# A change to a kernel

A Trainium2 kernel in Tile for eight cores. Each change is traced through the code before it is run; then its result is given, and at the end why.

## The inputs

From the reference program:

~~~python
D_MODEL = 1024
BATCH = 1
SEQ = 256
DEPTH = 1
POOL_WINDOWS = (2, 4, 8, 16)
POOL_GROUPS = 4
POOL_GC = 64
POOL_W = POOL_GROUPS * POOL_GC
M_HEADS = 4
M_DH = 64
M_W = M_HEADS * M_DH
M_CONV = 4
M_CHUNK = 128
A_HEADS = 8
A_DH = 64
A_W = A_HEADS * A_DH
MOBA_BLOCK = 256
MOBA_TOPK = 3
Q_BLOCK = 128
MIX_W = POOL_W + M_W + A_W
OFF_MQK = POOL_W
OFF_MV = OFF_MQK + 2 * M_W
OFF_MO = OFF_MV + M_W
OFF_MI = OFF_MO + M_W
OFF_MF = OFF_MI + M_HEADS
OFF_A = OFF_MF + M_HEADS
IN_W = OFF_A + 3 * A_W
D_FF = 2816
FFN_CONV = 3
EPS = 1e-6
kernel_name = 'hybrid_pool_mlstm_moba_convffn'
_drawn_inputs = setup_float32
def setup_float32(seed: int = 0) -> dict:
    key = jax.random.key(0)
    ks = jax.random.split(key, 18)
    nrm = jax.random.normal
    f32 = jnp.float32
    return {
        'x': nrm(ks[0], (BATCH, SEQ, D_MODEL), f32),
        'ln1_g': 1.0 + 0.02 * nrm(ks[1], (DEPTH, D_MODEL), f32),
        'w_in': nrm(ks[2], (DEPTH, D_MODEL, IN_W), f32) * D_MODEL ** -0.5,
        'pool_w': nrm(ks[3], (DEPTH, POOL_GROUPS, POOL_GC, POOL_GC), f32) * POOL_GC ** -0.5,
        'pool_scale': 1.0 + 0.1 * nrm(ks[4], (DEPTH, POOL_W), f32),
        'm_conv': nrm(ks[5], (DEPTH, M_CONV, 2 * M_W), f32) * M_CONV ** -0.5,
        'm_b_i': 0.1 * nrm(ks[6], (DEPTH, M_HEADS), f32),
        'm_b_f': jnp.linspace(3.0, 6.0, M_HEADS, dtype=f32)[None, :] + 0.01 * nrm(ks[7], (DEPTH, M_HEADS), f32),
        'm_norm_g': 1.0 + 0.02 * nrm(ks[8], (DEPTH, M_W), f32),
        'a_q_g': 1.0 + 0.02 * nrm(ks[9], (DEPTH, A_DH), f32),
        'a_k_g': 1.0 + 0.02 * nrm(ks[10], (DEPTH, A_DH), f32),
        'w_out': nrm(ks[11], (DEPTH, MIX_W, D_MODEL), f32) * MIX_W ** -0.5,
        'ln2_g': 1.0 + 0.02 * nrm(ks[12], (DEPTH, D_MODEL), f32),
        'w_up': nrm(ks[13], (DEPTH, D_MODEL, 2 * D_FF), f32) * D_MODEL ** -0.5,
        'ffn_conv': nrm(ks[14], (DEPTH, FFN_CONV, 2 * D_FF), f32) * FFN_CONV ** -0.5,
        'w_down': nrm(ks[15], (DEPTH, D_FF, D_MODEL), f32) * D_FF ** -0.5,
    }
def setup_float32(seed=0):
    import zlib
    import numpy as np
    out = dict(_drawn_inputs(seed))
    spreads = {}
    factors = {'ln1_g': 3.854,
     'm_b_i': 195.212,
     'm_norm_g': 29.081,
     'a_q_g': 8.0,
     'a_k_g': 8.0,
     'ln2_g': 4.284}
    for name, (base, spread) in spreads.items():
        noise = np.random.default_rng([zlib.crc32(name.encode()), seed]).standard_normal(out[name].shape)
        drawn = base * np.exp(spread * noise) if base else spread * noise
        out[name] = __import__('jax').numpy.asarray(drawn.astype(out[name].dtype))
    for name, factor in factors.items():
        out[name] = (out[name] * factor).astype(out[name].dtype)
    return out
def setup_inputs():
    return {k: jnp.asarray(v).astype(jnp.bfloat16) for k, v in setup_float32(0).items()}
~~~

## The kernel

This version passes the check below.

~~~python
import numpy as np
import ml_dtypes
import concourse.bass as bass
from concourse import mybir
dt = mybir.dt
F32, BF, F32R = dt.float32, dt.bfloat16, dt.float32r
AF = mybir.ActivationFunctionType
OP = mybir.AluOpType
AX = mybir.AxisListType
ALL = ("core_a", "core_b", "hbm")
EPS = 1e-6
NEG = -1e30
WARM1, WARM2, WARM3 = 4, 3, 5
GROUPS = [list(range(8))]
def input_shard_spec():
    return {"w_out": (None, None, ALL), "w_down": (None, ALL, None)}
def _consts():
    i = np.arange(128)
    ident = np.eye(128)
    upper = (i[:, None] <= i[None, :]).astype(np.float32)
    mask_e = np.where(i[:, None] <= i[None, :], 0.0, NEG)
    mask_l = np.where(i[None, :] <= i[:, None], 0.0, NEG)
    return np.concatenate([ident, -upper, -mask_e, mask_l], axis=1).astype(ml_dtypes.bfloat16)
def _pool_mats():
    out = np.zeros((4, 128, 384), np.float32)
    for g, w in enumerate((2, 4, 8, 16)):
        a = np.zeros((256, 256), np.float32)
        for t in range(256):
            lo = max(t + 1 - w, 0)
            a[t, lo:t + 1] = 1.0 / (t + 1 - lo)
            a[t, t] -= 1.0
        out[g, :, 0:256] = a[:, 0:128].T
        out[g, :, 256:384] = a[128:256, 128:256].T
    return out.reshape(512, 384).astype(ml_dtypes.bfloat16)
def kernel(tc, ins, outs):
    nc = tc.nc
    with tc.sbuf_pool(name="sb", bufs=1) as sb, tc.psum_pool(name="ps", bufs=1) as ps:
        with tc.manual_schedule():
            _emit(nc, tc, sb, ps, ins, outs[0])
def _emit(nc, tc, sb, ps, ins, out):
    x, w_in, w_up = ins["x"][0], ins["w_in"][0], ins["w_up"][0]
    cb_dram = nc.inline_tensor(_consts(), name="cb_const")
    pm_dram = nc.inline_tensor(_pool_mats(), name="pm_const")
    V, A, T, G = nc.vector, nc.scalar, nc.tensor, nc.gpsimd
    def S(shape, dtype, name):
        return sb.tile(shape, dtype, name=name)
    def P(shape, dtype, name, bank):
        return ps.tile(shape, dtype, name=name, tag="b%d" % bank)
    mix_all = [S([128, 8, 128], BF, "mix_all%d" % t) for t in range(2)]
    x1_all = [S([128, 8, 128], BF, "x1_all%d" % t) for t in range(2)]
    ssq_all = [S([128, 8, 1], F32, "ssq_all%d" % t) for t in range(2)]
    a2a_in = [S([128, 8, 128], BF, "a2a_in%d" % t) for t in range(2)]
    fin = [S([128, 8, 128], BF, "fin%d" % t) for t in range(2)]
    xs = S([128, 2, 1024], BF, "xs")
    cb = S([128, 512], BF, "cb")
    rowa = S([8, 128], BF, "rowa")
    rowb = S([6, 128], BF, "rowb")
    rowc = S([3, 128], BF, "rowc")
    frow = S([64, 352], BF, "frow")
    wg = S([128, 8, 8], BF, "wg")
    wqk = S([128, 8, 128], BF, "wqk")
    wm = S([128, 8, 128], BF, "wm")
    wv = S([128, 8, 224], BF, "wv")
    b8 = S([128, 8], BF, "b8")
    pw = S([64, 32], BF, "pw")
    pm = S([128, 384], BF, "pm")
    xo = S([128, 2, 128], BF, "xo")
    V.memset(rowb[:], 0.0)
    V.memset(rowc[:], 0.0)
    nc.sync.dma_start(out=xs[:, 0], in_=x[0:128, :])
    nc.sync.dma_start(out=cb[:, 0:128], in_=cb_dram[:, 0:128])
    nc.sync.dma_start(out=xs[:, 1], in_=x[128:256, :])
    A.preload_act_table_set("natural_log_exp_and_others")
    ap = A.partition_id()
    ah = ap // 2
    A.dma_start(out=wm[:, :, 0:64], in_=w_in[:, bass.ds(ah * 64 + 256, 64)].rearrange("(k p) d -> p k d", p=128))
    A.dma_start(out=wm[:, :, 64:128], in_=w_in[:, bass.ds(ah * 64 + 512, 64)].rearrange("(k p) d -> p k d", p=128))
    nc.sync.dma_start(out=wg[:], in_=w_in[:, 1280:1288].rearrange("(k p) d -> p k d", p=128))
    sp = nc.sync.partition_id()
    sh = sp // 2
    def wload(dst, off, n):
        nc.sync.dma_start(out=dst, in_=w_in[:, bass.ds(off, n)].rearrange("(k p) d -> p k d", p=128))
    nc.sync.dma_start(out=rowb[0:4, :].rearrange("j (a d) -> j a d", a=2),
                      in_=ins["m_conv"][0].rearrange("j (a d) -> j a d", a=2)[:, :, bass.ds(sh * 64, 64)])
    wload(wqk[:, :, 0:64], sp * 64 + 1288, 64)
    wload(wqk[:, :, 64:128], sp * 64 + 1800, 64)
    wload(wv[:, :, 64:128], sh * 64 + 768, 64)
    wload(wv[:, :, 0:64], sp * 64 + 2312, 64)
    wload(wv[:, :, 128:192], sh * 64, 64)
    wload(wv[:, :, 192:224], sp * 32 + 1024, 32)
    G.dma_start(out=rowa[:], in_=ins["ln1_g"][0].rearrange("(k p) -> k p", p=128))
    G.dma_start(out=cb[:, 128:512], in_=cb_dram[:, 128:512])
    G.dma_start(out=rowb[4:5, 0:64], in_=ins["a_q_g"][:, :])
    G.dma_start(out=rowb[5:6, 0:64], in_=ins["a_k_g"][:, :])
    G.dma_start(out=b8[:, 0:4], in_=ins["m_b_i"][:, :].to_broadcast([128, 4]))
    G.dma_start(out=b8[:, 4:8], in_=ins["m_b_f"][:, :].to_broadcast([128, 4]))
    G.memset(frow[:], 0.0)
    gp = G.partition_id()
    gh = gp // 2
    fc = ins["ffn_conv"][0]
    G.dma_start(out=frow[0:3, :], in_=fc[:, bass.ds(gp * 352, 352)])
    G.dma_start(out=frow[32:35, :], in_=fc[:, bass.ds(gp * 352 + 2816, 352)])
    G.dma_start(out=rowc[0:1, 0:32], in_=ins["pool_scale"][:, bass.ds(gp * 32, 32)])
    G.dma_start(out=rowc[1:2, 0:32], in_=ins["m_norm_g"][:, bass.ds(gp * 32, 32)])
    G.dma_start(out=rowc[2:3, :], in_=ins["ln2_g"][:, bass.ds(gp * 128, 128)])
    G.dma_start(out=pm[:], in_=pm_dram[bass.ds(gh * 128, 128), :])
    G.dma_start(out=pw[:], in_=ins["pool_w"][0].rearrange("g c d -> (g c) d")[bass.ds(gh * 64, 64), bass.ds((gp % 2) * 32, 32)])
    G.dma_start(out=xo[:], in_=x[:, bass.ds(gp * 128, 128)].rearrange("(t p) d -> p t d", p=128))
    wo = S([128, 8, 128], BF, "wo")
    wod = ins["w_out"][0]
    nc.sync.dma_start(out=wo[0:64], in_=wod[512:1024].rearrange("(r p) d -> p r d", p=64))
    nc.sync.dma_start(out=wo[64:96], in_=wod[0:256].rearrange("(r p) d -> p r d", p=32))
    nc.sync.dma_start(out=wo[96:128], in_=wod[256:512].rearrange("(r p) d -> p r d", p=32))
    wu = S([128, 8, 2, 352], BF, "wu")
    for a in range(2):
        nc.sync.dma_start(out=wu[:, :, a, :], in_=w_up[:, bass.ds(sp * 352 + 2816 * a, 352)].rearrange("(k p) d -> p k d", p=128))
    wd = S([128, 3, 1024], BF, "wd")
    nc.sync.dma_start(out=wd[:, 0:2], in_=ins["w_down"][0][0:256].rearrange("(k p) d -> p k d", p=128))
    nc.sync.dma_start(out=wd[0:96, 2], in_=ins["w_down"][0][256:352])
    ones_b = S([128, 512], BF, "ones_b")
    nones = S([128, 128], F32, "nones")
    zpad = S([128, 259], BF, "zpad")
    vz = S([128, 2, 193], BF, "vz")
    zer = S([128, 128], F32, "zer")
    epsc = S([128, 1], F32, "epsc")
    us = S([128, 3, 2, 258], BF, "us")
    V.memset(ones_b[:], 1.0)
    V.memset(nones[:], -1.0)
    V.memset(zpad[:, 0:3], 0.0)
    V.memset(vz[:, :, 128:129], 1.0)
    V.memset(zer[:], 0.0)
    V.memset(us[:, :, :, 0:2], 0.0)
    V.memset(epsc[:], EPS)
    lneps = S([128, 1], F32, "lneps")
    V.memset(lneps[:], float(np.log(EPS)))
    vp = V.partition_id()
    vh = vp // 2
    vo = (vp % 2) * 32
    dmy = P([128, 512], F32, "dmy", 7)
    def dummy(n, w=512):
        for _ in range(n):
            T.matmul(dmy[:, 0:w], ones_b[:, 0:128], ones_b[:, 0:w], start=True, stop=True)
    I_b, mE, mL = cb[:, 0:128], cb[:, 256:384], cb[:, 384:512]
    cf = S([128, 256], F32, "cf")
    I_f, nU_f = cf[:, 0:128], cf[:, 128:256]
    def rsqrt(dst, src, scale=1.0, bias=0.0):
        A.activation(dst, src, AF.Ln, scale=scale, bias=bias)
        A.activation(dst, dst, AF.Exp, scale=-0.5)
    cc_cm = tc.collective(replica_groups=GROUPS, shared_outs=[b[:] for b in mix_all + x1_all + ssq_all + a2a_in + fin], sems=10)
    cc = cc_cm.__enter__()
    s_mix, s_x1, s_a2a, s_fin, s_ssq = [cc.sems[2 * i:2 * i + 2] for i in range(5)]
    dummy(4)
    ssx = S([128, 2], F32, "ssx")
    junk = S([128, 1024], BF, "junk")
    junk2 = S([128, 2], F32, "junk2")
    pxT = [P([128, 4, 128], BF, "pxT%d" % i, (0, 1, 2, 6)[i]) for i in range(4)]
    pxT4 = P([128, 2, 128], BF, "pxT4", 4)
    xT = S([128, 2, 8, 128], BF, "xT")
    cola = S([128, 8], F32, "cola")
    colb = S([128, 6], F32, "colb")
    colc = S([128, 3], F32, "colc")
    fcol = S([128, 3, 64], F32, "fcol")
    Ir = S([128, 128], F32R, "Ir")
    ptra = P([128, 8], BF, "ptra", 5)
    V.tensor_copy(cf[:, 0:128], cb[:, 0:128])
    V.tensor_copy(Ir[:], cb[:, 0:128])
    for t in range(2):
        for k in range(8):
            dst = pxT4[:, k - 6] if t == 1 and k >= 6 else pxT[2 * t + k // 4][:, k % 4]
            T.transpose(dst, xs[:, t, k * 128:k * 128 + 128], I_b)
            if t == 0 and k == 3:
                T.transpose(ptra[:], rowa[:], I_b[0:8, 0:8])
                V.tensor_copy(cola[:], ptra[:])
        A.activation(junk[:], xs[:, t], AF.Square, accum_out=ssx[:, t:t + 1])
        for h in range(2):
            n = 2 if t == 1 and h == 1 else 4
            V.tensor_tensor(xT[:, t, 4 * h:4 * h + n], pxT[2 * t + h][:, 0:n],
                            cola[:, 4 * h:4 * h + n].unsqueeze(2).to_broadcast([128, n, 128]), OP.mult)
    r = S([128, 2], F32R, "r")
    A.activation(junk2[:], ssx[:], AF.Ln, scale=1.0 / 1024, bias=epsc[:])
    A.activation(xT[:, 1, 6], pxT4[:, 0], AF.Copy, scale=cola[:, 6:7])
    A.activation(xT[:, 1, 7], pxT4[:, 1], AF.Copy, scale=cola[:, 7:8])
    A.activation(r[:], junk2[:], AF.Exp, scale=-0.5)
    ptrb = P([128, 6], BF, "ptrb", 5)
    T.transpose(ptrb[:], rowb[:], I_b[0:6, 0:6])
    V.tensor_copy(colb[:], ptrb[:])
    diag = S([128, 4, 128], BF, "diag")
    for j in range(1):
        V.tensor_scalar(diag[:, j], I_b, colb[:, j:j + 1], None, OP.mult)
    pg = P([128, 2, 8], F32, "pg", 3)
    for t in range(2):
        for k in range(8):
            T.matmul(pg[:, t], xT[:, t, k], wg[:, k], start=k == 0, stop=k == 7)
    prbc = P([128, 256], F32, "prbc", 6)
    for t in range(2):
        T.matmul(prbc[:, t * 128:t * 128 + 128], r[:, t:t + 1].to_broadcast([128, 128]), Ir[:], start=True, stop=True)
    rbc = S([128, 256], F32, "rbc")
    A.copy(rbc[:], prbc[:])
    gz = S([128, 2, 2], F32, "gz")
    V.tensor_tensor(gz[:].unsqueeze(3), pg[:].rearrange("p t (a h) -> p t a h", a=2)[:, :, :, bass.ds(vh, 1)],
                    r[:].bitcast(F32).unsqueeze(2).unsqueeze(3).to_broadcast([128, 2, 2, 1]), OP.mult)
    V.tensor_copy(cf[:, 128:256], cb[:, 128:256])
    V.tensor_tensor(gz[:].unsqueeze(3), gz[:].unsqueeze(3),
                    b8[:].rearrange("p (a h) -> p a h", a=2)[:, :, bass.ds(vh, 1)].unsqueeze(1).to_broadcast([128, 2, 2, 1]), OP.add)
    gi, gf = gz[:, :, 0], gz[:, :, 1]
    for j in range(1, 2):
        V.tensor_scalar(diag[:, j], I_b, colb[:, j:j + 1], None, OP.mult)
    gqk = S([64, 1], F32, "gqk")
    V.tensor_scalar(gqk[:], colb[0:64, 4:5], colb[0:64, 5:6], 0.125, OP.mult, OP.mult)
    tl = S([128, 2], F32, "tl")
    V.scalar_tensor_tensor(tl[:], gf, -1.0, gf, OP.mult, OP.min)
    for j in range(2, 4):
        V.tensor_scalar(diag[:, j], I_b, colb[:, j:j + 1], None, OP.mult)
    A.activation(tl[:], tl[:], AF.Exp)
    A.activation(tl[:], tl[:], AF.Ln, bias=1.0)
    pzT = P([128, 256], F32, "pzT", 0)
    for k in range(8):
        T.matmul(pzT[:], wm[:, k], xT[:, :, k], start=k == 0, stop=k == 7)
    lf = S([128, 2], F32, "lf")
    V.scalar_tensor_tensor(lf[:], gf, 0.0, tl[:], OP.min, OP.subtract)
    V.tensor_tensor(zpad[:, 3:259], pzT[:], rbc[:], OP.mult)
    rf = r[:].bitcast(F32)
    epsv = S([128, 2], F32, "epsv")
    eps64 = S([128, 2], BF, "eps64")
    negr = S([128, 2], F32, "negr")
    V.tensor_scalar(epsv[:], ssx[:], EPS / 1024, EPS * EPS, OP.mult, OP.add)
    V.tensor_scalar(eps64[:], ssx[:], EPS / 16, 64 * EPS * EPS, OP.mult, OP.add)
    V.tensor_scalar(negr[:], rf, -1.0, None, OP.mult)
    pqk = P([128, 256], F32, "pqk", 2)
    pgc = P([128, 2], F32, "pgc", 3)
    for k in range(8):
        T.matmul(pqk[:], wqk[:, k], xT[:, :, k], start=k == 0, stop=k == 7)
        if k == 2:
            T.matmul(pgc[:], nU_f, lf[:], start=True, stop=False, skip_group_check=True)
            T.matmul(pgc[:, 1:2], nones[:], lf[:, 0:1], start=False, stop=True, skip_group_check=True)
    ng = S([128, 2], F32, "ng")
    acol = S([128, 2], F32, "acol")
    V.tensor_tensor(acol[:], gi, pgc[:], OP.add)
    V.tensor_copy(ng[:], pgc[:])
    pc = P([128, 256], F32, "pc", 6)
    for j in range(4):
        T.matmul(pc[:], diag[:, j], zpad[:, j:j + 256], start=j == 0, stop=j == 3)
    sqk = S([128, 256], BF, "sqk")
    A.activation(sqk[:], pqk[:], AF.Square)
    qT = S([64, 256], F32R, "qT")
    kT = S([64, 256], F32R, "kT")
    A.activation(qT[:], pqk[0:64], AF.Copy, scale=gqk[:])
    ec = S([128, 256], F32, "ec")
    A.activation(ec[:], pc[:], AF.Exp, scale=-1.0)
    pab = [P([128, 128], F32, "pab%d" % t, (5, 0)[t]) for t in range(2)]
    for t in range(2):
        T.matmul(pab[t][:], acol[:, t:t + 1].to_broadcast([128, 128]), I_f, start=True, stop=True)
    M = S([128, 256], F32, "M")
    V.tensor_tensor_scan(M[:, 0:128], zer[:], pab[0][:], 0.0, OP.max, OP.max)
    V.tensor_tensor_scan(M[:, 128:256], zer[:], pab[1][:], M[:, 127:128], OP.max, OP.max)
    fd = S([128, 18, 128], BF, "fd")
    def taps(eng, aj, ms):
        for m in ms:
            mc = 96 if m == 2 else 128
            for a, j in aj:
                eng.tensor_scalar(fd[0:mc, a * 9 + j * 3 + m, 0:mc], I_b[0:mc, 0:mc], fcol[0:mc, m, 32 * a + j:32 * a + j + 1], None, OP.mult)
    AJ = [(a, j) for a in range(2) for j in range(3)]
    pz = P([128, 2, 128], F32, "pz", 4)
    pz2 = P([128, 2, 96], F32, "pz2", 7)
    def proj(dst, lo, hi, ts):
        for t in ts:
            for k in range(8):
                T.matmul(dst[:, t], xT[:, t, k], wv[:, k, lo:hi], start=k == 0, stop=k == 7)
    psk = P([128, 260], F32, "psk", 1)
    for t in range(2):
        T.matmul(psk[64:128, t * 128:t * 128 + 128], eps64[:, t:t + 1].to_broadcast([128, 64]), I_b, start=True, stop=False)
        T.matmul(psk[64:128, t * 128:t * 128 + 128], ones_b[64:128, 0:64], sqk[64:128, t * 128:t * 128 + 128], start=False, stop=True)
    for t in range(2):
        T.matmul(psk[:, 256 + t:257 + t], sqk[0:64, t * 128:t * 128 + 128], ones_b[0:64, 0:1], start=True, stop=True)
    proj(pz, 0, 128, [0])
    pmc = P([128, 2], F32, "pmc", 3)
    for t in range(2):
        T.matmul(pmc[:, t:t + 1], M[0:1, t * 128:t * 128 + 128], nones[0:1, 0:1], start=True, stop=True)
    proj(pz, 0, 128, [1])
    pfr = P([128, 3, 64], BF, "pfr", 5)
    for m in range(3):
        mc = 96 if m == 2 else 128
        T.transpose(pfr[0:mc, m], frow[:, m * 128:m * 128 + mc], I_b[0:64, 0:64])
    ptrc = P([128, 3], BF, "ptrc", 7)
    T.transpose(ptrc[:], rowc[:], I_b[0:3, 0:3])
    rk = S([128, 256], F32, "rk")
    A.activation(ec[:], ec[:], AF.Ln, bias=1.0)
    A.activation(ec[:], ec[:], AF.Exp, scale=-1.0)
    rsqrt(rk[64:128], psk[64:128, 0:256], 1.0 / 64)
    E = S([128, 3, 128], F32, "E")
    G.tensor_scalar(E[:, 1], M[:, 128:256], acol[:, 0:1], 0.0, OP.subtract, OP.max)
    V.scalar_tensor_tensor(E[:, 0], M[:, 0:128], acol[:, 0:1], mE, OP.subtract, OP.max)
    mq = S([64, 256], BF, "mq")
    mk = S([64, 256], BF, "mk")
    V.tensor_tensor(mq[:], pc[0:64], ec[0:64], OP.mult)
    V.scalar_tensor_tensor(mk[:], pc[64:128], 0.125, ec[64:128], OP.mult, OP.mult)
    rq = S([128, 2], F32, "rq")
    V.scalar_tensor_tensor(rq[:], psk[:, 256:258], 1.0 / 64, epsv[:], OP.mult, OP.add)
    V.tensor_tensor(kT[:], pqk[64:128], rk[64:128], OP.mult)
    V.scalar_tensor_tensor(E[:, 2], M[:, 128:256], acol[:, 1:2], mE, OP.subtract, OP.max)
    nmt = S([128, 2], F32, "nmt")
    V.tensor_tensor(nmt[:], pmc[:], ng[:], OP.add)
    va = vz[:, :, 0:64]
    A.copy(fcol[:, 0:2], pfr[:, 0:2])
    A.copy(fcol[0:96, 2], pfr[0:96, 2])
    rsqrt(rq[:], rq[:])
    A.activation(E[:], E[:], AF.Exp, scale=-1.0)
    taps(G, AJ, [0])
    pqkm = P([128, 3, 128], F32, "pqkm", 0)
    T.matmul(pqkm[:, 0:2].rearrange("p a b -> p (a b)"), mk[:, 0:128], mq[:], start=True, stop=True)
    T.matmul(pqkm[:, 2], mk[:, 128:256], mq[:, 128:256], start=True, stop=True)
    pS = [P([128, 256], F32, "pS0", 6), P([128, 256], F32, "pS1", 1)]
    for t in range(2):
        n = 128 * (t + 1)
        T.matmul(pS[t][:, n - 128:n], I_b, mL, start=True, stop=False, skip_group_check=True)
        T.matmul(pS[t][:, 0:n], qT[:, t * 128:t * 128 + 128], kT[:, 0:n], start=False, stop=True, skip_group_check=True)
    proj(pz2, 128, 224, [0])
    nmax = S([128, 2], F32, "nmax")
    V.tensor_scalar(nmt[:], nmt[:], 40.0, -34.0, OP.min, OP.max)
    V.tensor_tensor(vz[:, :, 0:128], pz[:], rf.unsqueeze(2).to_broadcast([128, 2, 128]), OP.mult)
    V.tensor_reduce(nmax[:, 0:1], pS[0][:, 0:128], AX.X, OP.max, negate=True)
    W = S([128, 3, 128], BF, "W")
    V.tensor_tensor(W[:], pqkm[:], E[:], OP.mult)
    V.tensor_tensor(nmax[:, 0:1], nmax[:, 0:1], rq[:, 0:1], OP.mult)
    V.tensor_reduce(nmax[:, 1:2], pS[1][:], AX.X, OP.max, negate=True)
    pn = P([128, 2, 65], F32, "pn", 3)
    T.matmul(pn[:, 0], W[:, 0], vz[:, 0, 64:129], start=True, stop=True)
    T.matmul(pn[:, 1], W[:, 1], vz[:, 0, 64:129], start=True, stop=False)
    T.matmul(pn[:, 1], W[:, 2], vz[:, 1, 64:129], start=False, stop=True)
    proj(pz2, 128, 224, [1])
    eD = S([128, 2], F32, "eD")
    den = S([128, 2], F32, "den")
    sqn = S([128, 2, 64], F32, "sqn")
    rsum = S([128, 2], F32, "rsum")
    Pm = S([128, 2, 256], BF, "Pm")
    eo = S([128, 2, 32], F32, "eo")
    rinv = S([128, 2], F32, "rinv")
    dg = S([128, 2, 128], BF, "dg")
    nsq = S([128, 2], F32, "nsq")
    hr = S([128, 2], F32, "hr")
    dT = S([64, 256], BF, "dT")
    PT = S([128, 3, 128], BF, "PT")
    hm = S([128, 2, 32], BF, "hm")
    mixT = [S([128, 128], BF, "mixT%d" % t) for t in range(2)]
    V.tensor_tensor(nmax[:, 1:2], nmax[:, 1:2], rq[:, 1:2], OP.mult)
    psc = S([128, 1], F32, "psc")
    V.tensor_copy(colc[:], ptrc[:])
    A.activation(eD[:], nmt[:], AF.Exp, scale=2.0, bias=lneps[:])
    A.activation(Pm[:, 0, 0:128], pS[0][:, 0:128], AF.Exp, bias=nmax[:, 0:1], scale=rq[:, 0:1], accum_out=rsum[:, 0:1])
    V.tensor_copy(den[:].unsqueeze(2), pn[:, :, 64:65])
    for t in range(2):
        A.activation(sqn[:, t], pn[:, t, 0:64], AF.Square, accum_out=nsq[:, t:t + 1])
    V.reciprocal(rinv[:, 0:1], rsum[:, 0:1])
    V.scalar_tensor_tensor(den[:], den[:], EPS, den[:], OP.mult, OP.mult)
    V.tensor_scalar(dg[:, 0], I_b, rinv[:, 0:1], None, OP.mult)
    V.tensor_tensor(eD[:], den[:], eD[:], OP.max)
    A.activation(Pm[:, 1], pS[1][:], AF.Exp, bias=nmax[:, 1:2], scale=rq[:, 1:2], accum_out=rsum[:, 1:2])
    for t in range(2):
        A.activation(hr[:, t:t + 1], nsq[:, t:t + 1], AF.Ln, scale=1.0 / 64, bias=eD[:, t:t + 1])
    V.tensor_tensor(vz[:, :, 129:193], pz2[:, :, 0:64], rf.unsqueeze(2).to_broadcast([128, 2, 64]), OP.mult)
    for t in range(2):
        A.activation(eo[:, t], pz2[:, t, 64:96], AF.Exp, scale=negr[:, t:t + 1])
    A.activation(hr[:], hr[:], AF.Exp, scale=-0.5)
    A.activation(eo[:], eo[:], AF.Ln, bias=1.0)
    V.reciprocal(rinv[:, 1:2], rsum[:, 1:2])
    pPT = [P([128, 128], F32, "pPT0", 2), P([128, 2, 128], F32, "pPT1", 6)]
    T.matmul(pPT[0][:], Pm[:, 0, 0:128], dg[:, 0], start=True, stop=True)
    V.tensor_scalar(dg[:, 1], I_b, rinv[:, 1:2], None, OP.mult)
    pd = P([64, 256], F32, "pd", 0)
    T.matmul(pd[:], vz[:, 0, 129:193], pm[:, 0:256], start=True, stop=False)
    T.matmul(pd[:, 128:256], vz[:, 1, 129:193], pm[:, 256:384], start=False, stop=True)
    A.copy(PT[:, 0], pPT[0][:])
    A.activation(eo[:], eo[:], AF.Exp, scale=-1.0)
    T.matmul(pPT[1][:, 0], Pm[:, 1, 0:128], dg[:, 1], start=True, stop=True)
    T.matmul(pPT[1][:, 1], Pm[:, 1, 128:256], dg[:, 1], start=True, stop=True)
    po = [P([64, 128], F32, "po0", 5), P([64, 128], F32, "po1", 1)]
    T.matmul(po[0][:], va[:, 0], PT[:, 0], start=True, stop=True)
    A.copy(PT[:, 1:3], pPT[1][:])
    V.tensor_copy(psc[64:96], colc[0:32, 0:1])
    V.tensor_copy(psc[96:128], colc[0:32, 1:2])
    V.tensor_copy(dT[:], pd[:])
    for t in range(2):
        V.scalar_tensor_tensor(hm[:, t], pn[:, t, bass.ds(vo, 32)], hr[:, t:t + 1], eo[:, t], OP.mult, OP.mult)
    py = P([128, 256], F32, "py", 0)
    T.matmul(py[64:96], pw[:], dT[:], start=True, stop=True)
    ph = [P([128, 128], F32, "ph%d" % t, (2, 7)[t]) for t in range(2)]
    for t in range(2):
        T.matmul(ph[t][96:128], hm[:, t], I_b, start=True, stop=True)
    T.matmul(po[1][:], va[:, 0], PT[:, 1], start=True, stop=False)
    T.matmul(po[1][:], va[:, 1], PT[:, 2], start=False, stop=True)
    A.copy(mixT[0][0:64], po[0][:])
    for t in range(2):
        A.activation(mixT[t][64:96], py[64:96, t * 128:t * 128 + 128], AF.Copy, scale=psc[64:96])
        V.tensor_scalar(mixT[t][96:128], ph[t][96:128], psc[96:128], None, OP.mult)
    A.copy(mixT[1][0:64], po[1][:])
    HT = range(2)
    for t in HT:
        cc.remote_dma_broadcast_einops(mix_all[t][:], mixT[t][:], remote_sem=s_mix[t], repeat="R p f -> S p R f")
    taps(V, AJ, [1, 2])
    px1 = [P([128, 128], F32, "px1_%d" % t, 5 + t) for t in HT]
    for t in HT:
        T.matmul(px1[t][:], xo[:, t], I_b, start=True, stop=False, skip_group_check=True)
    dmy = P([128, 512], F32, "dmy3", 4)
    dummy(WARM1)
    x1g = [S([128, 128], BF, "x1g%d" % t) for t in HT]
    x1q = [S([128, 128], BF, "x1q%d" % t) for t in HT]
    x1f = S([128, 2, 128], F32, "x1f")
    pss = P([128, 2], F32, "pss", 7)
    ssq = [S([128, 1], F32, "ssq%d" % t) for t in HT]
    for t in HT:
        cc.wait_inc(s_mix[t], 16, acquire=[mix_all[t][:]])
        for k in range(8):
            T.matmul(px1[t][:], wo[:, k], mix_all[t][:, k], start=False, stop=k == 7, skip_group_check=True)
        V.tensor_scalar(x1g[t][:], px1[t][:], colc[:, 2:3], None, OP.mult)
        cc.remote_dma_broadcast_einops(x1_all[t][:], x1g[t][:], remote_sem=s_x1[t], repeat="R p f -> S p R f")
        A.activation(x1q[t][:], px1[t][:], AF.Square)
    for t in HT:
        T.matmul(pss[:, t:t + 1], x1q[t][:], ones_b[:, 0:1], start=True, stop=True)
        V.tensor_copy(ssq[t][:], pss[:, t:t + 1])
        cc.remote_dma_broadcast_einops(ssq_all[t][:], ssq[t][:], remote_sem=s_ssq[t], repeat="R p f -> S p R f")
        A.copy(x1f[:, t], px1[t][:])
    dummy(WARM2)
    act = S([128, 3, 256], BF, "act")
    sg = S([128, 3, 128], F32, "sg")
    dn = [S([128, 8, 128], BF, "dn%d" % t) for t in HT]
    res = [S([128, 128], BF, "res%d" % t) for t in HT]
    r2 = [S([128, 1], F32R, "r2_%d" % t) for t in HT]
    q2 = [S([128, 1], F32, "q2_%d" % t) for t in HT]
    r2bc = [S([128, 128], F32, "r2bc%d" % t) for t in HT]
    pu, pcv, pdn, pf = {}, {}, {}, {}
    def mcs(m):
        return 96 if m == 2 else 128
    def norm(t):
        V.tensor_reduce(q2[t][:], ssq_all[t][:].rearrange("p r t -> p t r"), AX.X, OP.add)
        A.activation(q2[t][:], q2[t][:], AF.Ln, scale=1.0 / 1024, bias=epsc[:])
        A.activation(r2[t][:], q2[t][:], AF.Exp, scale=-0.5)
    def bcast(t):
        pr2 = P([128, 128], F32, "pr2_%d" % t, 3 + 4 * t)
        T.matmul(pr2[:], r2[t][:].to_broadcast([128, 128]), Ir[:], start=True, stop=True)
        V.tensor_copy(r2bc[t][:], pr2[:])
    def up(t, m):
        pu[t, m] = P([128, 2, 128], F32, "pu%d%d" % (t, m), m)
        for a in range(2):
            for k in range(8):
                T.matmul(pu[t, m][0:mcs(m), a], wu[:, k, a, m * 128:m * 128 + mcs(m)], x1_all[t][:, k], start=k == 0, stop=k == 7)
    def scale(t, m):
        mc = mcs(m)
        V.tensor_tensor(us[0:mc, m, :, 2 + 128 * t:130 + 128 * t], pu[t, m][0:mc],
                        r2bc[t][0:mc].unsqueeze(1).to_broadcast([mc, 2, 128]), OP.mult)
    def conv(t, m):
        mc = mcs(m)
        pcv[t, m] = P([128, 2, 128], F32, "pcv%d%d" % (t, m), 3 + m % 2)
        for a in range(2):
            for j in range(3):
                T.matmul(pcv[t, m][0:mc, a], fd[0:mc, a * 9 + j * 3 + m, 0:mc], us[0:mc, m, a, 128 * t + j:128 * t + j + 128], start=j == 0, stop=j == 2)
        A.activation(sg[0:mc, m], pcv[t, m][0:mc, 0], AF.Silu)
        V.tensor_tensor(act[0:mc, m, t * 128:t * 128 + 128], sg[0:mc, m], pcv[t, m][0:mc, 1], OP.mult)
    def down(t, m):
        mc = mcs(m)
        for n in range(2):
            if m == 0:
                pdn[t, n] = P([128, 512], F32, "pdn%d%d" % (t, n), 5 + n)
            T.matmul(pdn[t, n][:], act[0:mc, m, t * 128:t * 128 + 128], wd[0:mc, m, n * 512:n * 512 + 512], start=m == 0, stop=m == 2)
    def scatter(t):
        for n in range(2):
            dst, src = dn[t][:, 4 * n:4 * n + 4], pdn[t, n][:].rearrange("p (c f) -> p c f", c=4)
            if n == 0:
                V.tensor_copy(dst, src)
            else:
                A.copy(dst, src)
        cc.remote_dma_broadcast_einops(a2a_in[t][:], dn[t][:], remote_sem=s_a2a[t], rearrange="R p S f -> S p R f")
    def total(t):
        cc.wait_inc(s_a2a[t], 16, acquire=[a2a_in[t][:]])
        for k in range(8):
            T.matmul(pf[t][:], I_b, a2a_in[t][:, k], start=False, stop=k == 7, skip_group_check=True)
        V.tensor_copy(res[t][:], pf[t][:])
        cc.remote_dma_broadcast_einops(fin[t][:], res[t][:], remote_sem=s_fin[t], repeat="R p f -> S p R f")
    def residual(t):
        pf[t] = P([128, 128], F32, "pf%d" % t, t)
        T.matmul(pf[t][:], x1f[:, t], I_f, start=True, stop=False, skip_group_check=True)
    def store(t):
        cc.wait_inc(s_fin[t], 16, acquire=[fin[t][:]])
        nc.sync.dma_start(out=out[0, t * 128:t * 128 + 128, :], in_=fin[t][:].rearrange("p r f -> p (r f)"))
    cc.wait_inc(s_x1[0], 16, acquire=[x1_all[0][:]])
    up(0, 0)
    for t in HT:
        cc.wait_inc(s_ssq[t], 16, acquire=[ssq_all[t][:]])
        norm(t)
    up(0, 1)
    bcast(0)
    cc.wait_inc(s_x1[1], 16, acquire=[x1_all[1][:]])
    A.preload_act_table_set("silu_and_others")
    scale(0, 0)
    up(0, 2)
    scale(0, 1)
    bcast(1)
    conv(0, 0)
    scale(0, 2)
    up(1, 0)
    conv(0, 1)
    scale(1, 0)
    up(1, 1)
    conv(0, 2)
    scale(1, 1)
    down(0, 0)
    up(1, 2)
    down(0, 1)
    scale(1, 2)
    down(0, 2)
    scatter(0)
    conv(1, 0)
    conv(1, 1)
    residual(0)
    residual(1)
    conv(1, 2)
    down(1, 0)
    down(1, 1)
    down(1, 2)
    scatter(1)
    total(0)
    store(0)
    dmy = P([128, 512], F32, "dmy2", 2)
    dummy(WARM3)
    total(1)
    store(1)
    cc_cm.__exit__(None, None, None)
~~~

## The check

Each version is built for the chip and then run in the instruction-level simulator with its race detector on. The run must end, and the outputs must be finite and agree with the reference within bounds. A version can fail by a data race, a semaphore race, a deadlock, NaN or inf, wrong values, a read of memory that it has not written, or a refusal by the build. The simulator fills memory that was never written with NaN and refuses most reads of bytes that still belong to an earlier tile. Tile gives a tile its slot at its first write; tiles of one tag take their slots in the order in which the code first writes them, while other ready work may be reordered; a deadlock over slots is found when the kernel is built. The race detector takes semaphore waits and drains, with what follows from them, as order. Queue order serves between TensorE's matmuls and transposes, except in the row-tile case below; on another engine it does not order a compute instruction's write after an earlier compute instruction's read, whatever the distance. It also counts as data races, when nothing orders them, two engines on one PSUM bank and 32-partition quadrant, reads included; two matmuls from different row tiles of one tiling mode into one bank and quadrant; and two Pool instructions in which different Q7 cores both read or both write the same 16 partitions, the cores being counted from each operand's start partition. A wait on an engine's compute instruction covers its earlier compute instructions. Most reads of SBUF or PSUM bytes last written under another tensor's name are refused, padding included.

## Change 1, to the kernel above

~~~diff
--- before.py
+++ after.py
@@ -62,10 +62,11 @@
     wm = S([128, 8, 128], BF, "wm")
     wv = S([128, 8, 224], BF, "wv")
     b8 = S([128, 8], BF, "b8")
-    pw = S([64, 32], BF, "pw")
+    pw = S([128, 128], BF, "pw")
     pm = S([128, 384], BF, "pm")
     xo = S([128, 2, 128], BF, "xo")
     V.memset(rowb[:], 0.0)
+    V.memset(pw[:], 0.0)
     V.memset(rowc[:], 0.0)
     nc.sync.dma_start(out=xs[:, 0], in_=x[0:128, :])
     nc.sync.dma_start(out=cb[:, 0:128], in_=cb_dram[:, 0:128])
@@ -104,7 +105,7 @@
     G.dma_start(out=rowc[1:2, 0:32], in_=ins["m_norm_g"][:, bass.ds(gp * 32, 32)])
     G.dma_start(out=rowc[2:3, :], in_=ins["ln2_g"][:, bass.ds(gp * 128, 128)])
     G.dma_start(out=pm[:], in_=pm_dram[bass.ds(gh * 128, 128), :])
-    G.dma_start(out=pw[:], in_=ins["pool_w"][0].rearrange("g c d -> (g c) d")[bass.ds(gh * 64, 64), bass.ds((gp % 2) * 32, 32)])
+    G.dma_start(out=pw[0:64, 64:96], in_=ins["pool_w"][0].rearrange("g c d -> (g c) d")[bass.ds(gh * 64, 64), bass.ds((gp % 2) * 32, 32)])
     G.dma_start(out=xo[:], in_=x[:, bass.ds(gp * 128, 128)].rearrange("(t p) d -> p t d", p=128))
     wo = S([128, 8, 128], BF, "wo")
     wod = ins["w_out"][0]
@@ -120,14 +121,23 @@
     ones_b = S([128, 512], BF, "ones_b")
     nones = S([128, 128], F32, "nones")
     zpad = S([128, 259], BF, "zpad")
-    vz = S([128, 2, 193], BF, "vz")
+    vz = S([128, 2, 384], BF, "vz")
+    hm = S([128, 2, 128], BF, "hm")
+    blk = S([128, 128], BF, "blk")
+    psc = S([128, 1], F32, "psc")
     zer = S([128, 128], F32, "zer")
     epsc = S([128, 1], F32, "epsc")
     us = S([128, 3, 2, 258], BF, "us")
     V.memset(ones_b[:], 1.0)
     V.memset(nones[:], -1.0)
     V.memset(zpad[:, 0:3], 0.0)
-    V.memset(vz[:, :, 128:129], 1.0)
+    V.memset(vz[:, :, 64:128], 0.0)
+    V.memset(vz[:, :, 192:193], 1.0)
+    V.memset(vz[:, :, 320:384], 0.0)
+    V.memset(hm[:], 0.0)
+    V.memset(blk[0:64], 0.0)
+    V.memset(blk[64:128], 1.0)
+    V.memset(psc[0:64], 1.0)
     V.memset(zer[:], 0.0)
     V.memset(us[:, :, :, 0:2], 0.0)
     V.memset(epsc[:], EPS)
@@ -237,19 +247,19 @@
     acol = S([128, 2], F32, "acol")
     V.tensor_tensor(acol[:], gi, pgc[:], OP.add)
     V.tensor_copy(ng[:], pgc[:])
-    pc = P([128, 256], F32, "pc", 6)
-    for j in range(4):
-        T.matmul(pc[:], diag[:, j], zpad[:, j:j + 256], start=j == 0, stop=j == 3)
     sqk = S([128, 256], BF, "sqk")
     A.activation(sqk[:], pqk[:], AF.Square)
     qT = S([64, 256], F32R, "qT")
     kT = S([64, 256], F32R, "kT")
     A.activation(qT[:], pqk[0:64], AF.Copy, scale=gqk[:])
     ec = S([128, 256], F32, "ec")
+    pab = [P([128, 128], F32, "pab%d" % t, (5, 0)[t]) for t in range(2)]
+    for t in range(2):
+        T.matmul(pab[t][:], acol[:, t:t + 1].to_broadcast([128, 128]), I_f, start=True, stop=True)
+    pc = P([128, 256], F32, "pc", 6)
+    for j in range(4):
+        T.matmul(pc[:], diag[:, j], zpad[:, j:j + 256], start=j == 0, stop=j == 3)
     A.activation(ec[:], pc[:], AF.Exp, scale=-1.0)
-    pab = [P([128, 128], F32, "pab%d" % t, (5, 0)[t]) for t in range(2)]
-    for t in range(2):
-        T.matmul(pab[t][:], acol[:, t:t + 1].to_broadcast([128, 128]), I_f, start=True, stop=True)
     M = S([128, 256], F32, "M")
     V.tensor_tensor_scan(M[:, 0:128], zer[:], pab[0][:], 0.0, OP.max, OP.max)
     V.tensor_tensor_scan(M[:, 128:256], zer[:], pab[1][:], M[:, 127:128], OP.max, OP.max)
@@ -268,21 +278,21 @@
                 T.matmul(dst[:, t], xT[:, t, k], wv[:, k, lo:hi], start=k == 0, stop=k == 7)
     psk = P([128, 260], F32, "psk", 1)
     for t in range(2):
-        T.matmul(psk[64:128, t * 128:t * 128 + 128], eps64[:, t:t + 1].to_broadcast([128, 64]), I_b, start=True, stop=False)
-        T.matmul(psk[64:128, t * 128:t * 128 + 128], ones_b[64:128, 0:64], sqk[64:128, t * 128:t * 128 + 128], start=False, stop=True)
+        T.matmul(psk[:, t * 128:t * 128 + 128], eps64[:, t:t + 1].to_broadcast([128, 128]), I_b, start=t == 0, stop=False, skip_group_check=True)
+    T.matmul(psk[:, 0:256], blk[:], sqk[:], start=False, stop=True, skip_group_check=True)
     for t in range(2):
         T.matmul(psk[:, 256 + t:257 + t], sqk[0:64, t * 128:t * 128 + 128], ones_b[0:64, 0:1], start=True, stop=True)
     proj(pz, 0, 128, [0])
-    pmc = P([128, 2], F32, "pmc", 3)
-    for t in range(2):
-        T.matmul(pmc[:, t:t + 1], M[0:1, t * 128:t * 128 + 128], nones[0:1, 0:1], start=True, stop=True)
-    proj(pz, 0, 128, [1])
-    pfr = P([128, 3, 64], BF, "pfr", 5)
+    pfr = P([128, 3, 64], BF, "pfr", 0)
     for m in range(3):
         mc = 96 if m == 2 else 128
         T.transpose(pfr[0:mc, m], frow[:, m * 128:m * 128 + mc], I_b[0:64, 0:64])
     ptrc = P([128, 3], BF, "ptrc", 7)
     T.transpose(ptrc[:], rowc[:], I_b[0:3, 0:3])
+    pmc = P([128, 2], F32, "pmc", 3)
+    for t in range(2):
+        T.matmul(pmc[:, t:t + 1], M[0:1, t * 128:t * 128 + 128], nones[0:1, 0:1], start=True, stop=True)
+    proj(pz, 0, 128, [1])
     rk = S([128, 256], F32, "rk")
     A.activation(ec[:], ec[:], AF.Ln, bias=1.0)
     A.activation(ec[:], ec[:], AF.Exp, scale=-1.0)
@@ -290,6 +300,7 @@
     E = S([128, 3, 128], F32, "E")
     G.tensor_scalar(E[:, 1], M[:, 128:256], acol[:, 0:1], 0.0, OP.subtract, OP.max)
     V.scalar_tensor_tensor(E[:, 0], M[:, 0:128], acol[:, 0:1], mE, OP.subtract, OP.max)
+    V.scalar_tensor_tensor(E[:, 2], M[:, 128:256], acol[:, 1:2], mE, OP.subtract, OP.max)
     mq = S([64, 256], BF, "mq")
     mk = S([64, 256], BF, "mk")
     V.tensor_tensor(mq[:], pc[0:64], ec[0:64], OP.mult)
@@ -297,14 +308,14 @@
     rq = S([128, 2], F32, "rq")
     V.scalar_tensor_tensor(rq[:], psk[:, 256:258], 1.0 / 64, epsv[:], OP.mult, OP.add)
     V.tensor_tensor(kT[:], pqk[64:128], rk[64:128], OP.mult)
-    V.scalar_tensor_tensor(E[:, 2], M[:, 128:256], acol[:, 1:2], mE, OP.subtract, OP.max)
+    V.tensor_copy(colc[:], ptrc[:])
     nmt = S([128, 2], F32, "nmt")
     V.tensor_tensor(nmt[:], pmc[:], ng[:], OP.add)
-    va = vz[:, :, 0:64]
+    va = vz[:, :, 0:128]
+    A.activation(E[:], E[:], AF.Exp, scale=-1.0)
     A.copy(fcol[:, 0:2], pfr[:, 0:2])
     A.copy(fcol[0:96, 2], pfr[0:96, 2])
     rsqrt(rq[:], rq[:])
-    A.activation(E[:], E[:], AF.Exp, scale=-1.0)
     taps(G, AJ, [0])
     pqkm = P([128, 3, 128], F32, "pqkm", 0)
     T.matmul(pqkm[:, 0:2].rearrange("p a b -> p (a b)"), mk[:, 0:128], mq[:], start=True, stop=True)
@@ -314,20 +325,20 @@
         n = 128 * (t + 1)
         T.matmul(pS[t][:, n - 128:n], I_b, mL, start=True, stop=False, skip_group_check=True)
         T.matmul(pS[t][:, 0:n], qT[:, t * 128:t * 128 + 128], kT[:, 0:n], start=False, stop=True, skip_group_check=True)
-    proj(pz2, 128, 224, [0])
     nmax = S([128, 2], F32, "nmax")
     V.tensor_scalar(nmt[:], nmt[:], 40.0, -34.0, OP.min, OP.max)
-    V.tensor_tensor(vz[:, :, 0:128], pz[:], rf.unsqueeze(2).to_broadcast([128, 2, 128]), OP.mult)
+    V.tensor_tensor(vz[:, :, 0:256].rearrange("p t (w d) -> p t w d", w=2)[:, :, :, 0:64], pz[:].rearrange("p t (w d) -> p t w d", w=2),
+                    rf.unsqueeze(2).unsqueeze(3).to_broadcast([128, 2, 2, 64]), OP.mult)
     V.tensor_reduce(nmax[:, 0:1], pS[0][:, 0:128], AX.X, OP.max, negate=True)
     W = S([128, 3, 128], BF, "W")
     V.tensor_tensor(W[:], pqkm[:], E[:], OP.mult)
     V.tensor_tensor(nmax[:, 0:1], nmax[:, 0:1], rq[:, 0:1], OP.mult)
     V.tensor_reduce(nmax[:, 1:2], pS[1][:], AX.X, OP.max, negate=True)
     pn = P([128, 2, 65], F32, "pn", 3)
-    T.matmul(pn[:, 0], W[:, 0], vz[:, 0, 64:129], start=True, stop=True)
-    T.matmul(pn[:, 1], W[:, 1], vz[:, 0, 64:129], start=True, stop=False)
-    T.matmul(pn[:, 1], W[:, 2], vz[:, 1, 64:129], start=False, stop=True)
-    proj(pz2, 128, 224, [1])
+    T.matmul(pn[:, 0], W[:, 0], vz[:, 0, 128:193], start=True, stop=True)
+    T.matmul(pn[:, 1], W[:, 1], vz[:, 0, 128:193], start=True, stop=False)
+    T.matmul(pn[:, 1], W[:, 2], vz[:, 1, 128:193], start=False, stop=True)
+    proj(pz2, 128, 224, [0, 1])
     eD = S([128, 2], F32, "eD")
     den = S([128, 2], F32, "den")
     sqn = S([128, 2, 64], F32, "sqn")
@@ -338,13 +349,10 @@
     dg = S([128, 2, 128], BF, "dg")
     nsq = S([128, 2], F32, "nsq")
     hr = S([128, 2], F32, "hr")
-    dT = S([64, 256], BF, "dT")
+    dT = S([128, 256], BF, "dT")
     PT = S([128, 3, 128], BF, "PT")
-    hm = S([128, 2, 32], BF, "hm")
     mixT = [S([128, 128], BF, "mixT%d" % t) for t in range(2)]
     V.tensor_tensor(nmax[:, 1:2], nmax[:, 1:2], rq[:, 1:2], OP.mult)
-    psc = S([128, 1], F32, "psc")
-    V.tensor_copy(colc[:], ptrc[:])
     A.activation(eD[:], nmt[:], AF.Exp, scale=2.0, bias=lneps[:])
     A.activation(Pm[:, 0, 0:128], pS[0][:, 0:128], AF.Exp, bias=nmax[:, 0:1], scale=rq[:, 0:1], accum_out=rsum[:, 0:1])
     V.tensor_copy(den[:].unsqueeze(2), pn[:, :, 64:65])
@@ -357,7 +365,7 @@
     A.activation(Pm[:, 1], pS[1][:], AF.Exp, bias=nmax[:, 1:2], scale=rq[:, 1:2], accum_out=rsum[:, 1:2])
     for t in range(2):
         A.activation(hr[:, t:t + 1], nsq[:, t:t + 1], AF.Ln, scale=1.0 / 64, bias=eD[:, t:t + 1])
-    V.tensor_tensor(vz[:, :, 129:193], pz2[:, :, 0:64], rf.unsqueeze(2).to_broadcast([128, 2, 64]), OP.mult)
+    V.tensor_tensor(vz[:, :, 256:320], pz2[:, :, 0:64], rf.unsqueeze(2).to_broadcast([128, 2, 64]), OP.mult)
     for t in range(2):
         A.activation(eo[:, t], pz2[:, t, 64:96], AF.Exp, scale=negr[:, t:t + 1])
     A.activation(hr[:], hr[:], AF.Exp, scale=-0.5)
@@ -366,33 +374,27 @@
     pPT = [P([128, 128], F32, "pPT0", 2), P([128, 2, 128], F32, "pPT1", 6)]
     T.matmul(pPT[0][:], Pm[:, 0, 0:128], dg[:, 0], start=True, stop=True)
     V.tensor_scalar(dg[:, 1], I_b, rinv[:, 1:2], None, OP.mult)
-    pd = P([64, 256], F32, "pd", 0)
-    T.matmul(pd[:], vz[:, 0, 129:193], pm[:, 0:256], start=True, stop=False)
-    T.matmul(pd[:, 128:256], vz[:, 1, 129:193], pm[:, 256:384], start=False, stop=True)
+    pd = P([128, 256], F32, "pd", 0)
+    T.matmul(pd[:], vz[:, 0, 256:384], pm[:, 0:256], start=True, stop=False)
+    T.matmul(pd[:, 128:256], vz[:, 1, 256:384], pm[:, 256:384], start=False, stop=True)
     A.copy(PT[:, 0], pPT[0][:])
     A.activation(eo[:], eo[:], AF.Exp, scale=-1.0)
     T.matmul(pPT[1][:, 0], Pm[:, 1, 0:128], dg[:, 1], start=True, stop=True)
     T.matmul(pPT[1][:, 1], Pm[:, 1, 128:256], dg[:, 1], start=True, stop=True)
-    po = [P([64, 128], F32, "po0", 5), P([64, 128], F32, "po1", 1)]
-    T.matmul(po[0][:], va[:, 0], PT[:, 0], start=True, stop=True)
+    pmx = [P([128, 128], F32, "pmx%d" % t, (5, 1)[t]) for t in range(2)]
+    T.matmul(pmx[0][:], va[:, 0], PT[:, 0], start=True, stop=False)
     A.copy(PT[:, 1:3], pPT[1][:])
-    V.tensor_copy(psc[64:96], colc[0:32, 0:1])
-    V.tensor_copy(psc[96:128], colc[0:32, 1:2])
     V.tensor_copy(dT[:], pd[:])
     for t in range(2):
-        V.scalar_tensor_tensor(hm[:, t], pn[:, t, bass.ds(vo, 32)], hr[:, t:t + 1], eo[:, t], OP.mult, OP.mult)
-    py = P([128, 256], F32, "py", 0)
-    T.matmul(py[64:96], pw[:], dT[:], start=True, stop=True)
-    ph = [P([128, 128], F32, "ph%d" % t, (2, 7)[t]) for t in range(2)]
-    for t in range(2):
-        T.matmul(ph[t][96:128], hm[:, t], I_b, start=True, stop=True)
-    T.matmul(po[1][:], va[:, 0], PT[:, 1], start=True, stop=False)
-    T.matmul(po[1][:], va[:, 1], PT[:, 2], start=False, stop=True)
-    A.copy(mixT[0][0:64], po[0][:])
-    for t in range(2):
-        A.activation(mixT[t][64:96], py[64:96, t * 128:t * 128 + 128], AF.Copy, scale=psc[64:96])
-        V.tensor_scalar(mixT[t][96:128], ph[t][96:128], psc[96:128], None, OP.mult)
-    A.copy(mixT[1][0:64], po[1][:])
+        V.scalar_tensor_tensor(hm[:, t, 96:128], pn[:, t, bass.ds(vo, 32)], hr[:, t:t + 1], eo[:, t], OP.mult, OP.mult)
+    T.matmul(pmx[0][:], pw[:], dT[:, 0:128], start=False, stop=False)
+    T.matmul(pmx[1][:], pw[:], dT[:, 128:256], start=True, stop=False)
+    T.matmul(pmx[0][:], hm[:, 0], I_b, start=False, stop=True)
+    T.matmul(pmx[1][:], hm[:, 1], I_b, start=False, stop=False)
+    T.matmul(pmx[1][:], va[:, 0], PT[:, 1], start=False, stop=False)
+    T.matmul(pmx[1][:], va[:, 1], PT[:, 2], start=False, stop=True)
+    V.tensor_scalar(mixT[0][:], pmx[0][:], psc[:], None, OP.mult)
+    A.activation(mixT[1][:], pmx[1][:], AF.Copy, scale=psc[:])
     HT = range(2)
     for t in HT:
         cc.remote_dma_broadcast_einops(mix_all[t][:], mixT[t][:], remote_sem=s_mix[t], repeat="R p f -> S p R f")
~~~

### Trace

1. The diff in order.
 - `pw` grows from [64, 32] to [128, 128], with a VectorE memset of 0. Its DMA now lands in `pw[0:64, 64:96]`.
 - `vz` grows to [128, 2, 384]. `hm` [128, 2, 128], `blk` [128, 128] and `psc` [128, 1] are created early, with memsets over parts of them.
 - `pab` (banks 5, 0) is issued before `pc` (bank 6).
 - `psk` (bank 1) is filled by full-width matmuls through `blk`.
 - `pfr` moves from bank 5 to bank 0. It and `ptrc` (bank 7) are now issued before `pmc` (bank 3).
 - The `E[:, 2]` op and the `colc` copy move up on VectorE, and the `E` exponential moves up on ScalarE.
 - `va` becomes 128 wide, the `pz` scaling uses a 4-D pattern, `pn` reads `vz` 128:193, and `proj(pz2)` becomes one call.
 - `dT` and `pd` become 128 partitions. `po`, `py` and `ph` are replaced by `pmx` (banks 5, 1), and one op per tile produces each `mixT`.
 - The two `V.tensor_copy(psc[...], colc[...])` lines are deleted.

2. `pw`: does the DMA fill conflict with the memset? `V.memset(pw[:], 0.0)` precedes `G.dma_start(out=pw[0:64, 64:96], ...)` in the code, so Tile records the write after write and inserts the wait. The source slice is 64 rows by 32 columns, matching 0:64 by 64:96. All 128 x 128 elements are written.

3. `vz` columns by writer: 0:64 and 128:192 come from the `pz` scaling. Its target `vz[:, :, 0:256]` viewed as (w=2, d=128) and cut to 0:64 gives [128, 2, 2, 64], and `pz` viewed the same way has the same shape. Columns 64:128 are memset 0, 192 is memset 1, 256:320 come from `pz2`, and 320:384 are memset 0. Columns 193:256 have no writer.
 Who reads 193:256? `va` is 0:128, `pn` reads 128:193, and `pd` reads 256:384. Nothing reads the hole.

4. `psk` accumulation flags. At t=0 the matmul has `start=True`, which clears bank 1's bits in all four quadrants and writes columns 0:128. At t=1 `start=False` meets clear bits in 128:256, so it overwrites; the Trainium skill on PSUM states this overwrite. `blk` then adds over 0:256, where the bits are set.
 `blk` rows 0:64 are 0 and rows 64:128 are 1, so each output sums the squares of the k half, as before. The later `start=True` on columns 256 and 257 clears bits but not data, and nothing accumulates afterwards on 0:256. `rsqrt` reads `psk[64:128, 0:256]`, which holds the same number as before.

5. Bank order after the moves. Bank 0: `pxT0`, `pzT`, `pab1`, `pfr`, `pqkm`, `pd`, later `pu`. `pfr` needs the second scan to have read `pab1`; that scan needs only `pab0`, `pab1` and `zer`. `pqkm` needs the `fcol` copies on ScalarE, which now stand behind the `E` exponential. That needs `E[:, 0..2]`, hence `M`, `acol` and `mE`, and none of those needs `pqkm`. Is there a cycle? None appears.
 Bank 7: `dmy`, `ptrc`, `pz2`. `pz2` needs the `colc` copy, now earlier on VectorE. Just ahead of it are `rq` (from `psk`) and `kT` (from `rk`), both produced from matmuls issued before `pz2`. It closes.
 Bank 6: `prbc`, `pc`, `pS0`, `pPT1`. Bank 1: `pxT1`, `psk`, `pS1`, `pmx1`. Bank 5: `pab0`, then `pmx0`, then `px1_0`. Each waits only on readers of earlier products.

6. `pmx` groups. Tile 0 in bank 5: `va` with `PT[:, 0]` has `start=True`, then `pw`, then `hm` with `stop=True`. Tile 1 in bank 1: `pw` has `start=True`, then `hm`, then two `va` matmuls. Each tile has its own bank, so neither start clears the other.
 Do output rows agree with the old layout? `va` columns 64:128 are zero, so attention lands in rows 0:64; `pw` columns 64:96 put the pool in rows 64:96; `hm` columns 96:128 put the heads in rows 96:128. `dT` rows 64:128 come from zero columns of `vz` and `pw` rows 64:128 are zero. `hm` is memset before the write to 96:128. The lhsT and rhs partition counts are all 128, and all are bf16.

7. `psc`: who writes all 128 partitions before `V.tensor_scalar(mixT[0][:], pmx[0][:], psc[:], None, OP.mult)`? The tile is declared once, `psc = S([128, 1], F32, "psc")`. The one write in the new code is `V.memset(psc[0:64], 1.0)`.
 The old writers were `V.tensor_copy(psc[64:96], colc[0:32, 0:1])` and `V.tensor_copy(psc[96:128], colc[0:32, 1:2])`, both with a minus and neither with a plus elsewhere.

8. Could another line supply rows 64:128? `V.tensor_copy(colc[:], ptrc[:])` writes `colc` only. `rowc` rows 0 and 1 still hold `pool_scale` and `m_norm_g` at columns 0:32, so after transposition the values sit in `colc` partitions 0:32 and are never carried to 64:128 of `psc`. The remaining use of `colc` is `colc[:, 2:3]` for `x1g`. No DMA names `psc`. Partitions 64 to 127 of `psc` therefore have no writer.

9. Consequence: the VectorE op reads a per-partition scalar on partitions 0..127. Partitions 0..63 get 1.0, and partitions 64..127 get unwritten SBUF, which the simulator holds as NaN. `A.activation(mixT[1][:], pmx[1][:], AF.Copy, scale=psc[:])` reads the same rows. The product would be NaN in rows 64:128 of both `mixT`, broadcast into `mix_all` and contracted by `wo` into every row of `px1`. This holds on every schedule, since no write exists to be ordered.

10. Remaining places. `nmt`, `mq`, `mk`, `rk` and `pS` use the same data. `proj(pz2, 128, 224, [0, 1])` writes both halves before `pz2` is read. `A.copy(fcol[0:96, 2], ...)` matches the 96 rows written of `pfr`. PSUM inputs are one per VectorE op. SBUF growth is about 2 KiB per partition. No refusal by the build is visible.

11. Weighing: the widened matmuls, the flags and the bank order close. The certain fault is the read of `psc[64:128]`, whose writers were deleted while both reads span all 128 partitions. It is forecast to be met first, as a read of never-written memory; NaN in the outputs is the symptom that would follow from the same cause.

Verdict before the run: it reads memory that it has not written, or goes out of bounds (chance of passing: 3 in 100).

### Result

The version read memory that it had not written, or went out of bounds.

~~~text
concourse.bass_interp.WorkerFailure: Worker process crashed during simulation: 1 (exit code 1), 2 (exit code 1), 3 (exit code 1), 4 (exit code 1), 5 (exit code 1), 6 (exit code 1), 7 (exit code 1), 8 (exit code 1)
Worker 1 raised RuntimeError: Attempt to read data for sbuf tensor psc_180 (id: 39) accessed memory that's partially uninitialized
(The other workers' errors are in this exception's `raised`, and on stderr.)
~~~

## Trying a fix

Steps 7 to 9 found this fault: `psc_180`, partially uninitialized, is `psc`, whose partitions 64 to 127 have no writer. A repair can fill them from `colc`. Directly after the `colc` copy, the source is ready and both `mixT` reads come later. No other such slip appears.

~~~diff
--- before.py
+++ after.py
@@ -310,4 +310,6 @@
     V.tensor_tensor(kT[:], pqk[64:128], rk[64:128], OP.mult)
     V.tensor_copy(colc[:], ptrc[:])
+    V.tensor_copy(psc[64:96], colc[0:32, 0:1])
+    V.tensor_copy(psc[96:128], colc[0:32, 1:2])
     nmt = S([128, 2], F32, "nmt")
     V.tensor_tensor(nmt[:], pmc[:], ng[:], OP.add)
~~~

The memset and the two copies cover partitions 0:64, 64:96 and 96:128, so both reads of `psc` find 1.0, `pool_scale` and `m_norm_g` in the right rows. The copies need only `colc` and `ptrc`, add no tile and close no cycle in the bank order. The remaining risk is a fault hidden behind this read: the `psk` or `pmx` flags, or the widened `vz`. Those recount correctly, so a pass is likely. Chance of passing: 90 in 100.

The patched version passed the check.

The run confirms that the read of `psc` now finds written bytes and that no second fault stood behind it in the check; the patched version was not run on a chip. The patch cures the fault, since both gains scale their rows of `mixT` again. It gives up no part of the change. The place just before `V.tensor_copy(dT[:], pd[:])`, where the copies stood, would serve too.

## Why change 1 failed

The rule, that a version can fail by a read of memory that it has not written, comes from the check. Before the change, the same two copies came first, and the uses read only `psc[64:96]` and `psc[96:128]`.

A chip would be harmed too: by the code, rows 64 to 127 of both `mixT` would be scaled by whatever SBUF held, and the gains would be missing (not run).

The trace in hindsight. The forecast was right, and steps 7 and 8 decided it.

Step 1 says that the memsets cover parts of `hm`, `blk` and `psc`. That holds for `psc` only: they cover all of `hm` and `blk`.

Step 5's list "Bank 7: `dmy`, `ptrc`, `pz2`" has these tiles in the right order: `pz2` is declared before `ptrc`, but `ptrc` is written first, and the order of first writes is what counts. The lists of step 5 are incomplete: bank 6 first holds `pxT3`, bank 5 holds `ptra` and `ptrb` before `pab0`, and later tiles, such as `pss` and `pr2_1` in bank 7, are left out. Their conclusion, that the bank order closes, still holds.

The pass of the patched version settles the doubts of steps 4 and 6 (flags, row layout) for the simulator only.

To carry over. When several partial evacuations are merged into one full-width op with a per-partition scale, check that every partition that the op reads, of the scale tile and of its other inputs, still has a writer, and look among the deleted lines for the ones that filled it.
